# Transformer block with two FFNs, delta-rule and stick-breaking mixing, gated embedding

A Trainium2 kernel in Tile, and a series of changes to it. Each change is traced through the code, then its result is given.

The kernel runs the stages ffn1, mix, ffn2 and ple over 256 tokens of width 2048, held as two halves of 128. Weights arrive by DMA from `nc.sync` and are split into a high and a low float32r part, and `group` issues three matmuls per 128-row weight block and token half into PSUM banks. `project` copies its four 512-column results into `fs`, and `add` multiplies them by the diagonal `dg` on the tensor engine and adds them into the residual `hT`, unit by unit, as `prenorm` feeds the next group. Side work is written as generators on named lanes and as callbacks queued by `after`, both placed between the matmuls of the groups. The framework derives the semaphores from the order in which the code issues instructions and gives each tile its slot at its first write.

## The inputs

The reference program's inputs, by name, type and shape:

~~~text
x: float32 [1, 256, 2048]
p: float32 [1, 1, 256, 256]
ffn1_norm_pre: float32 [1, 2048]
ffn1_w_gate: float32 [1, 2048, 5632]
ffn1_w_up: float32 [1, 2048, 5632]
ffn1_w_down: float32 [1, 5632, 2048]
ffn1_norm_post: float32 [1, 2048]
mix_norm_pre: float32 [1, 2048]
w_in: float32 [1, 2048, 18464]
dn_conv_w: float32 [1, 4, 6144]
dn_A_log: float32 [1, 16]
dn_dt_bias: float32 [1, 16]
dn_out_norm: float32 [1, 128]
w_branch_dn: float32 [1, 2048, 2048]
w_branch_sb: float32 [1, 2048, 2048]
w_out: float32 [1, 2048, 2048]
mix_norm_post: float32 [1, 2048]
ffn2_norm_pre: float32 [1, 2048]
ffn2_w_gate: float32 [1, 2048, 5632]
ffn2_w_up: float32 [1, 2048, 5632]
ffn2_w_down: float32 [1, 5632, 2048]
ffn2_norm_post: float32 [1, 2048]
ple_norm_pre: float32 [1, 2048]
ple_w_gate: float32 [1, 2048, 2048]
ple_w_proj: float32 [1, 256, 2048]
ple_norm_post: float32 [1, 2048]
~~~

## The kernel

This version passes the check below. Parts that the changes do not touch are left out, as marked.

~~~python
from collections import deque
from contextlib import ExitStack
import numpy as np
import concourse.bass as bass
import concourse.tile as tile
from concourse import mybir
F32 = mybir.dt.float32
F32R = mybir.dt.float32r
I32 = mybir.dt.int32
AF = mybir.ActivationFunctionType
ALU = mybir.AluOpType
D = 2048
ENG = {mybir.EngineType.PE, mybir.EngineType.Activation, mybir.EngineType.DVE}
WIDE = 3
LEAD0, LEAD, SSQ, SKEW, TAIL = 3, 4, 11, 3, 5
BEHIND, KEEPS, KEEPD = 1, 2, 1
LAT = dict(a=0.3, c=0.3, d=0.3, s=3.0)
PEMAX, DEBT = 1.0, dict(a=1.0, c=1.2, d=1.2, s=1.2)
NX = 4
NST = 2
S = 256
FF = 5632
PLE = 256
EPS = 1e-6
KT = D // 128
QSCALE = 128.0 ** -0.5
CONSTS = ["ident", "tri", "sfx", "cm0", "cm1", "m1", "m2", "m4", "m8", "m16", "m32", "sbs", "ones", "sbm"]
def const_masks():
    i = np.arange(128)
    a, b = i[:, None], i[None, :]
    same = (a // 64) == (b // 64)
    t = {
# ... lines 33 to 44 left out
GAINS = ["ffn1_norm_pre", "ffn1_norm_post", "mix_norm_pre", "mix_norm_post", "ffn2_norm_pre", "ffn2_norm_post",
         "ple_norm_pre", "ple_norm_post"]
GCOL = {n: i * KT for i, n in enumerate(GAINS)}
C_HEAD = len(GAINS) * KT
C_CONV = C_HEAD + 1
C_AB = C_CONV + 48 * 4
NPAR = C_AB + 32
class Meter:
    def __init__(self, clocks, name, engine, price):
        self.clocks, self.name, self.engine, self.price = clocks, name, engine, price
    def __getattr__(self, op):
        fn = getattr(self.engine, op)
        def call(*a, **k):
            c = self.clocks
            c[self.name] = max(c[self.name], c["pe"]) + self.price(op, a, k)
            return fn(*a, **k)
        return call
def cols(x):
    return int(np.prod(x.shape[1:]))
def pe_price(op, a, k):
    if op == "transpose":
        return 0.115
    n = cols(a[2])
    return max(0.107, n / 2400) if a[2].dtype == F32R else 2 * max(0.107, n / 1200)
def dve_price(op, a, k):
    n = max(cols(x) for x in a[:2] if hasattr(x, "shape"))
    if op == "reciprocal":
        return 0.0062 * n
    return 0.064 + n / 960 + (0 if op == "tensor_tensor" else 0.066) + (0.127 if n < 64 else 0)
def act_price(op, a, k):
    return 0.06 + 0.0009 * cols(a[0]) if op == "activation" else 1.3
class Engines:
    def __init__(self, nc):
        self.nc = nc
        self.clocks = dict(pe=0.0, dve=0.0, act=0.0)
        self.tensor = Meter(self.clocks, "pe", nc.tensor, pe_price)
        self.vector = Meter(self.clocks, "dve", nc.vector, dve_price)
        self.scalar = Meter(self.clocks, "act", nc.scalar, act_price)
        self.sync, self.gpsimd = nc.sync, nc.gpsimd
class Block:
    def __init__(self, ctx, tc, a):
        self.tc, self.nc, self.a = tc, Engines(tc.nc), a
        self.clocks = self.nc.clocks
        mk = lambda name, bufs, **kw: ctx.enter_context(tc.tile_pool(name=name, bufs=bufs, **kw))
# ... lines 89 to 96 left out
        self.cst = self.cp.tile([128, len(CONSTS), 128], F32, name="cst")
        self.eps = self.cp.tile([128, 1], F32, name="eps")
        self.par = self.cp.tile([128, NPAR], F32, name="par")
# ... lines 100 to 108 left out
    def slot(self, name, dt=F32):
        return self.sl.tile([128, 1024], dt, name=name, tag="s4")
    def two(self, name):
        s = self.slot(name)
        return s[:, 0:512], s[:, 512:1024]
    def x2(self, name, dt=F32):
        return self.xp.tile([128, 512], dt, name=name, tag="x2")
    def bank(self, name):
        return self.pw.tile([128, 512], F32, name=name, tag="w")
    def gbank(self, name):
        return self.pg.tile([128, 512], F32, name=name, tag="g")
    def gbanks(self, name):
        return [self.gbank(f"{name}{t}") for t in range(2)]
    def small(self, shape, name, dt=F32, bufs=None):
        return self.sm.tile(shape, dt, name=name, bufs=bufs)
    def plan(self, ap, n):
        for i in range(n):
            self.halfq += [(len(self.queue), o) for o in range(0, ap.shape[2], 1024)]
            self.queue.append(ap[i])
    def _load(self):
        i = self.loaded
        ap = self.queue[i]
        w = ap.shape[1]
        t = self.wr.tile([128, 2048], F32, name=f"wraw{i}", tag="wraw")
        for o in range(0, w, 1024 if i == 0 else w):
            self.nc.sync.dma_start(t[:, o:min(w, o + (1024 if i == 0 else w))], ap[:, o:min(w, o + (1024 if i == 0 else w))])
        self.raw[i] = t
        self.loaded += 1
    def _split(self, wide):
# ... lines 138 to 144 left out
        else:
            hi = self.wh.tile([128, 1024], F32R, name=f"whi{i}_{o}", tag="whi")
            lo = self.wh.tile([128, 1024], F32R, name=f"wlo{i}_{o}", tag="wlo")
# ... lines 148 to 152 left out
    def half(self):
        if self.last is not None:
            self.release(self.last)
        self.last = self.used
        return self.take()
    def take(self):
        i = self.used
        self.used += 1
        while self.loaded < min(self.halfq[i][0] + 3, len(self.queue)):
            self._load()
        while self.free and self.split < len(self.halfq):
            self._split(self.free.pop(0))
        while self.rests and self.rests[0][0] <= i:
            self.rests.pop(0)[2]()
        return self.halves.pop(i)
    def release(self, i):
        if not self.kind[i] or self.boost:
            self.free.append(self.kind[i])
        while self.free and self.split < len(self.halfq):
            self._split(self.free.pop(0))
    def presplit(self):
        if self.split < len(self.halfq):
            while self.loaded < min(self.halfq[self.split][0] + 1, len(self.queue)):
                self._load()
            self._split(True)
    def after(self, n, fn):
        self.later.append((self.now + n, fn))
    def lane(self, name, gen):
        self.lanes.setdefault(name, [0.0, deque(), name[0]])[1].append(gen)
    def _advance(self, ln):
# ... lines 183 to 192 left out
    def pump(self):
# ... lines 194 to 202 left out
        while c["pe"] - t0 < PEMAX:
# ... lines 204 to 208 left out
            else:
                return
    def drain(self, *names):
        while any(self.lanes[n][1] for n in names if n in self.lanes):
            for n in names:
                if n in self.lanes and self.lanes[n][1]:
                    self._advance(self.lanes[n])
    def keep(self, n, *names):
        while any(len(self.lanes[k][1]) > n for k in names if k in self.lanes):
            for k in names:
                if k in self.lanes and len(self.lanes[k][1]) > n:
                    self._advance(self.lanes[k])
    def flush(self):
        while self.later:
            due, self.later = sorted(self.later, key=lambda x: x[0]), []
            for _, f in due:
                f()
    def group(self, hi, lo, nk, ps, wide=0, first=0, last=0, hook=None):
        nc = self.nc
        def mm(k, t, j, whv, wlv):
            nc.tensor.matmul(ps[t], hi(k, t), whv[:, j, :], start=k == 0, stop=False)
            nc.tensor.matmul(ps[t], hi(k, t), wlv[:, j, :], start=False, stop=False)
            nc.tensor.matmul(ps[t], lo(k, t), whv[:, j, :], start=False, stop=k == nk - 1)
        view = lambda w: w.rearrange("p (k c) -> p k c", c=512)
        def run(c0, n, begin):
            if self.last is not None:
                self.release(self.last)
                self.last = None
            held = []
            ws = []
            for i in range(n):
                held.append(self.used)
                ws.append(self.take())
            for t in range(2):
                for i, (wh, wl) in enumerate(ws):
                    for j in range(2):
                        mm(c0 + 2 * i + j, t, j, view(wh), view(wl))
                    self.pump()
                    if begin and t == 0 and self.held:
                        self.release(self.held.pop(0))
                    if hook:
                        hook(t, i)
            while begin and self.held:
                self.release(self.held.pop(0))
            self.held += held
        if first:
            run(0, first, True)
        lim = nk - 2 * last
        for c0 in range(2 * first, lim, 2):
            wh, wl = self.half()
            while self.held:
                self.release(self.held.pop(0))
            n = (lim - 2 - c0) // 2
            self.boost = n < 2 * wide
            if self.boost and n % 2 == 0:
                self.presplit()
            order = [(j, t) for j in range(2) for t in range(2)]
            if c0 >= nk - 2:
                order = [(j, t) for t in range(2) for j in range(2)]
            for n, (j, t) in enumerate(order):
                mm(c0 + j, t, j, view(wh), view(wl))
                if n % 2 == 1:
                    self.pump()
        if last:
            run(lim, last, False)
        self.boost = False
    def pick(self, tiles):
        return lambda k, t: tiles[k // 4][:, (k % 4) * 256 + t * 128:(k % 4) * 256 + t * 128 + 128]
    def u_group(self, ps, **kw):
        hi = self.pick(self.uhi)
        def ready(k, t):
            i = self.where[k, t]
            lead = LEAD0 if i < len(self.units) - KT else LEAD if i < 4 else LEAD + 2
            while self.fed < min(i + lead, len(self.units)):
                self.feed()
            return hi(k, t)
        first = SKEW if self.skewed else 0
        self.skewed = False
        self.group(ready, self.pick(self.ulo), KT, ps, first=first, **kw)
    def feed(self):
        next(self.feeder)
        self.fed += 1
    def split_in(self, ps, hi, lo, t):
        pv = ps.rearrange("p (j t) -> p j t", t=128)
        sl = slice(t * 128, t * 128 + 128)
        hv = hi.rearrange("p (j t) -> p j t", t=256)[:, :, sl]
        lv = lo.rearrange("p (j t) -> p j t", t=256)[:, :, sl]
        self.nc.scalar.activation(hv, pv, AF.Copy)
        self.nc.vector.tensor_tensor(lv, pv, hv.bitcast(F32), ALU.subtract)
    def turn4(self, src, name):
        ps = self.bank(name)
        for j in range(4):
            self.nc.tensor.transpose(out=ps[:, j * 128:j * 128 + 128], in_=src[:, j * 128:j * 128 + 128],
                                     identity=self.c["ident"])
        return ps
    def rsqrt(self, v, n, out):
        for _ in self.rsqrt_steps(v, n, out):
            pass
    def rsqrt_steps(self, v, n, y):
        nc = self.nc
        it = self.small([128, n], "rsi", I32)
        w = self.small([128, n], "rsw")
        nv = self.small([128, n], "rsn")
        nc.vector.tensor_scalar(it, v.bitcast(I32), 1, None, ALU.logical_shift_right)
        nc.vector.tensor_scalar(nv, v, -0.5, None, ALU.mult)
        nc.vector.tensor_scalar(y.bitcast(I32), it, -1.0, float(0x5F3759DF), ALU.mult, ALU.add)
        for _ in range(3):
            nc.vector.tensor_tensor(w, y, y, ALU.mult)
            nc.vector.tensor_tensor(w, w, nv, ALU.mult)
            nc.vector.scalar_tensor_tensor(y, w, 1.5, y, ALU.add, ALU.mult)
            yield 0
    def prenorm(self, hT, gname, tag, add=None, delay=0):
        nc = self.nc
        self.uhi = [self.slot(f"uhi_{tag}{q}", F32R) for q in range(4)]
        self.ulo = [self.slot(f"ulo_{tag}{q}", F32R) for q in range(4)]
        g0 = GCOL[gname]
        n = 2 * SKEW if add else 0
        self.units = [(k, (t,)) for t in range(2) for k in range(n)] + [(k, (0, 1)) for k in range(n, KT)]
        self.where = {(k, t): i for i, (k, ts) in enumerate(self.units) for t in ts}
        def feeder():
            behind = []
            for k, ts in self.units:
                q, j = divmod(k, 4)
                sl = slice(j * 256 + ts[0] * 128, j * 256 + ts[-1] * 128 + 128)
                g = self.par[:, g0 + k:g0 + k + 1]
                if add:
                    add(k, ts)
                h = hT[q][:, sl]
                hi, lo = self.uhi[q][:, sl], self.ulo[q][:, sl]
                nc.scalar.activation(hi, h, AF.Copy, scale=g)
                if len(behind) == 2:
                    behind.pop(0)()
                behind.append(lambda a=lo, h=h, g=g, b=hi: nc.vector.scalar_tensor_tensor(
                    a, h, g, b.bitcast(F32), ALU.mult, ALU.subtract))
                if (k, ts) == self.units[-1]:
                    for f in behind:
                        f()
                yield
        self.feeder, self.fed = feeder(), 0
        self.skewed = bool(add)
        for _ in range(n or LEAD):
            self.feed()
        acc = self.slot(f"ssq_{tag}")
        def part(q):
            assert self.fed > self.where[4 * q + 3, 1]
            sq = self.slot(f"sq_{tag}{q}")
            nc.scalar.activation(sq, hT[q], AF.Square)
            nc.vector.tensor_reduce(acc[:, q * 256:q * 256 + 256], sq.rearrange("p (j t) -> p t j", t=256), mybir.AxisListType.X, ALU.add)
        tot = self.small([128, 256], "ssqt", bufs=1)
        v = self.small([128, 2], "vn")
        def total():
            nc.vector.tensor_reduce(tot, acc.rearrange("p (q t) -> p t q", t=256), mybir.AxisListType.X, ALU.add)
        def rows():
            ps = self.bank(f"pss_{tag}")
            for t in range(2):
                nc.tensor.matmul(ps[:, t * 128:t * 128 + 128], tot[:, t * 128:t * 128 + 128], self.c["ones"], start=True, stop=True)
            nc.vector.tensor_scalar(v, ps[:, 0:129:128], 1.0 / D, EPS, ALU.mult, ALU.add)
            self.rsqrt(v, 2, out=rstd)
            self.normed = True
            for f in self.waiting:
                f()
        self.normed, self.waiting = False, []
        rstd = self.small([128, 2], "rstd", bufs=2)
        self.rstd = rstd
        for q in range(4):
            self.after(SSQ + delay + 2 * q, lambda q=q: part(q))
        self.after(SSQ + delay + 8, total)
        self.after(SSQ + delay + 10, rows)
    def scaled(self, fn):
        if self.normed:
            fn()
        else:
            self.waiting.append(fn)
    def ffn(self, hT, tag, post, nxt, fill=None):
        nc = self.nc
        ng = FF // 512
# ... lines 385 to 401 left out
            def epi(g=g, ms=ms, hi=hi, lo=lo):
                ps = [self.turn4(ms[t], f"pt_{tag}{g}{t}") for t in range(2)]
                for t in range(2):
                    self.split_in(ps[t], hi, lo, t)
# ... lines 406 to 409 left out
    def project(self, hi, lo, nk, hT, tag, post, half, nxt, fill=None):
# ... lines 411 to 416 left out
        def square(cg, t):
            junk = self.x2(f"jk_{tag}{cg}{t}")
            nc.scalar.activation(junk, pf[t], AF.Square, accum_out=st[t][:, cg:cg + 1])
        def copy(cg, t):
            nc.vector.tensor_copy(fs[cg][:, t * 512:t * 512 + 512], pf[t])
        def factor(t):
            v = self.small([128, 1], "vp")
            nc.vector.tensor_reduce(v, st[t], mybir.AxisListType.X, ALU.add)
            r = self.post_rows(v, self.post_root(v))
            nc.vector.tensor_scalar(dg[t], self.c["ident"], r, half, ALU.mult, ALU.mult)
        state = {}
        def add(k, ts):
            q, j = divmod(k, 4)
            n = 4 // len(ts)
            if k % n == 0:
                state["b"] = self.bank(f"prow_{tag}{k}{ts[0]}")
                state["k"] = k
                for i in range(min(n, 2 * SKEW - k) if len(ts) == 1 else n):
                    for m, t in enumerate(ts):
                        nc.tensor.matmul(state["b"][:, (i * len(ts) + m) * 128:(i * len(ts) + m) * 128 + 128],
                                         fs[q][:, t * 512 + (j + i) * 128:t * 512 + (j + i) * 128 + 128],
                                         dg[t], start=True, stop=True)
            w = 128 * len(ts)
            h = hT[q][:, j * 256 + ts[0] * 128:j * 256 + ts[0] * 128 + w]
            o = (k - state["k"]) * w
            nc.vector.scalar_tensor_tensor(h, state["b"][:, o:o + w], self.par[:, g0 + k:g0 + k + 1], h, ALU.mult, ALU.add)
        def hook(t, i):
            if t == 0 and i == SKEW - 1:
                square(3, 0)
                factor(0)
            if t == 1 and i == SKEW - 2:
                self.prenorm(hT, nxt, tag + "x", add, 1)
        for cg in range(4):
            if cg == 3 and fill:
                fill()
            pf = self.gbanks(f"pf_{tag}{cg}")
            if cg < 3:
# ... lines 454 to 456 left out
                for t in range(2):
                    copy(cg, t)
            else:
                self.group(hi, lo, nk, pf, wide=WIDE, last=SKEW, hook=hook)
            if cg == 2:
                nc.scalar.preload_act_table_set("sqrt_and_others")
        square(3, 1)
        factor(1)
        for t in range(2):
            self.after(2 + t, lambda t=t: copy(3, t))
    def post_root(self, v):
        nc = self.nc
        s = self.small([128, cols(v)], "vs")
        nc.scalar.activation(s, v, AF.Sqrt, scale=1.0 / D, bias=self.eps)
        nc.vector.tensor_scalar(v, v, -0.5 / D, -0.5 * EPS, ALU.mult, ALU.add)
        return s
    def post_rows(self, v, s):
        nc = self.nc
        w, r = (self.small([128, cols(v)], n) for n in ("vw", "vr"))
        nc.vector.reciprocal(r, s)
        nc.vector.tensor_tensor(w, r, r, ALU.mult)
        nc.vector.tensor_tensor(w, w, v, ALU.mult)
        nc.vector.scalar_tensor_tensor(r, w, 1.5, r, ALU.add, ALU.mult)
        return r
    def mixer(self, hT, tag):
# ... lines 482 to 485 left out
        for hg in range(4):
# ... lines 487 to 492 left out
                def conv(pt=pt, y=y, i=i, hg=hg):
                    x = self.rows(pt, f"dn{hg}{i}")
                    self.lane("a", self.conv(x, y, 16 * i + 4 * hg, f"dn{hg}{i}"))
                    if hg == 0 and i == 0:
                        self.lane("a", self.decays())
# ... lines 498 to 501 left out
            for t in range(2):
                nc.scalar.activation(z[:, t * 512:t * 512 + 512], pz[t], AF.Silu, scale=self.rstd[:, t:t + 1])
            self.lane("a", self.silus(qkv, z, hg))
        for hg in range(4):
            qk = []
            for i in range(2):
# ... lines 508 to 510 left out
                x = self.rows(pt, f"sb{hg}{i}")
                self.lane("a", self.plain(x, y, QSCALE if i == 0 else 1.0, f"sb{hg}{i}"))
                qk.append(y)
            pv = self.gbanks(f"pv{hg}")
            self.u_group(pv)
            v = self.slot(f"sv{hg}")
            for t in range(2):
                nc.scalar.activation(v[:, t * 512:t * 512 + 512], pv[t], AF.Copy, scale=self.rstd[:, t:t + 1])
            self.osb.append(self.slot(f"osb{hg}"))
            self.lane("a", self.sticks(hg, *qk, v))
        merged = [self.slot(f"mg{q}") for q in range(4)]
        mhi, mlo = [], []
        nrstd = self.small([128, 2], "nrstd", bufs=1)
        nc.vector.tensor_scalar(nrstd, self.rstd, -1.0, None, ALU.mult)
        for br in range(2):
            for cg in range(4):
                if cg == 0:
                    self.drain("a", "c", "d0", "d1", *[f"s{i}" for i in range(NST) if br])
                    bhi = [self.slot(f"bh{br}{q}", F32R) for q in range(4)]
                    blo = [self.slot(f"bl{br}{q}", F32R) for q in range(4)]
                    self.lane("a", self.split_all(self.osb if br else self.odn, bhi, blo))
                pgt = self.gbanks(f"pgt{br}{cg}")
                self.u_group(pgt)
                sg = []
                for t in range(2):
                    x = self.x2(f"sg{br}{cg}{t}")
                    if br == 0:
                        nc.scalar.activation(x, pgt[t], AF.Exp, scale=nrstd[:, t:t + 1])
                        nc.scalar.activation(x, x, AF.Ln, bias=self.c["ones"][:, 0:1])
                        nc.scalar.activation(x, x, AF.Exp, scale=-1.0)
                    else:
                        nc.scalar.activation(x, pgt[t], AF.Sigmoid, scale=self.rstd[:, t:t + 1])
                    sg.append(x)
                if cg == 0:
                    self.drain("a")
                pb = self.gbanks(f"pb{br}{cg}")
                self.group(self.pick(bhi), self.pick(blo), KT, pb)
                for t in range(2):
                    m = merged[cg][:, t * 512:t * 512 + 512]
                    if br == 0:
                        nc.vector.tensor_tensor(m, pb[t], sg[t], ALU.mult)
                    else:
                        nc.vector.tensor_tensor(sg[t], pb[t], sg[t], ALU.mult)
                        nc.vector.tensor_tensor(m, m, sg[t], ALU.add)
# ... lines 555 to 557 left out
                    def epi(cg=cg):
                        for t in range(2):
                            ps = self.turn4(merged[cg][:, t * 512:t * 512 + 512], f"pm{cg}{t}")
                            self.split_in(ps, mhi[cg], mlo[cg], t)
                    self.after(2, epi)
        self.project(self.pick(mhi), self.pick(mlo), KT, hT, tag, "mix_norm_post", 1.0, "ffn2_norm_pre")
    def split_all(self, src, hi, lo):
        nc = self.nc
        for q in range(4):
            nc.scalar.activation(hi[q], src[q], AF.Copy)
            nc.vector.tensor_tensor(lo[q], src[q], hi[q].bitcast(F32), ALU.subtract)
            yield 1
    def rows(self, pt, name):
        x = []
        self.keep(BEHIND, "a")
        for t in range(2):
            y = self.x2(f"{name}x{t}")
            self.nc.scalar.activation(y, pt[t], AF.Copy, scale=self.rstd[:, t:t + 1])
            x.append(y)
        return x
    def pair(self, x, i, name):
        b = self.bank(f"{name}b{i}")
        for h in range(2):
            for t in range(2):
                o = h * 256 + t * 128
                self.nc.tensor.transpose(out=b[:, o:o + 128], in_=x[t][:, (2 * i + h) * 128:(2 * i + h) * 128 + 128],
                                         identity=self.c["ident"])
        return b
# ... lines 586 to 601 left out
    def silus(self, qkv, z, hg):
        nc = self.nc
        for y in qkv:
            nc.scalar.activation(y, y, AF.Silu)
            yield 1
        if hg == 3:
            nc.scalar.preload_act_table_set("natural_log_exp_and_others")
        self.delta(hg, *qkv, z)
    def plain(self, x, y, scale, name):
        for i in range(2):
            b = self.pair(x, i, name)
            self.nc.scalar.activation(y[:, i * 512:i * 512 + 512], b, AF.Copy, scale=scale)
            yield 1
    def decays(self):
# ... lines 616 to 635 left out
        x = self.cp.tile([128, 2, 32], F32, name="bax")
# ... lines 637 to 640 left out
        mk = lambda n: self.cp.tile([128, 2, 16], F32, name=n)
        beta, sp, e, l1 = mk("beta"), mk("sp"), mk("e"), mk("l1")
        gw = self.cp.tile([128, 128], F32, name="gw")
# ... lines 644 to 660 left out
        egl = self.cp.tile([128, 2, 2, 16], F32, name="egl")
# ... lines 662 to 673 left out
        for i in range(2):
            nc.scalar.activation(f(egl[:, i]), pc[:, 256 + 128 * i:288 + 128 * i], AF.Exp)
        self.dn = dict(beta=beta, gc=gc, egc=egc, esf=esf, egl=egl)
        yield 1
    def log1p(self, out, e, n):
        nc = self.nc
        w = self.small(list(e.shape), n + "w", bufs=1)
        m = self.small(list(e.shape), n + "m", bufs=1)
        nc.vector.tensor_scalar(w, e, 1.0, None, ALU.add)
        nc.scalar.activation(out, w, AF.Ln)
        nc.vector.tensor_scalar(w, w, 1.0, None, ALU.subtract)
        nc.vector.tensor_scalar(m, w, 0.0, None, ALU.is_equal)
        nc.vector.tensor_tensor(out, out, m, ALU.add)
        nc.vector.tensor_tensor(w, w, m, ALU.add)
        nc.vector.reciprocal(w, w)
        nc.vector.tensor_tensor(out, out, w, ALU.mult)
        nc.vector.tensor_tensor(out, out, e, ALU.mult)
    def delta(self, hg, q, k, v, z):
        self.odn.append(self.slot(f"odn{hg}"))
        s = dict(hg=hg, q=q, k=k, v=v, z=z, ready=False, done=False, out=self.odn[hg])
        self.keep(KEEPD, "c", "d0", "d1")
        self.lane("c", self.factors(s))
        self.lane("d0", self.chain(s, 0))
        self.lane("d1", self.chain(s, 1))
    def factors(self, s):
        nc, c, dn, hg = self.nc, self.c, self.dn, s["hg"]
        n0 = f"d{hg}"
        hs = slice(4 * hg, 4 * hg + 4)
        H = lambda x, h: x[:, h * 128:h * 128 + 128]
        vv = self.small([128, 16], "dvv")
        s["ktok"], s["ms"] = zip(*(self.two(f"{n0}{t}ktok") for t in range(2)))
        for w, src in enumerate((s["q"], s["k"])):
            for t in range(2):
                pt = self.bank(f"{n0}tk{w}{t}")
                for h in range(4):
                    nc.tensor.transpose(out=H(pt, h), in_=src[:, h * 256 + t * 128:h * 256 + t * 128 + 128],
                                        identity=c["ident"])
                sq = self.x2(f"{n0}sq{w}{t}")
                nc.scalar.activation(sq, pt, AF.Square)
                if w == 1:
                    nc.vector.tensor_copy(s["ktok"][t], pt)
                nc.vector.tensor_reduce(vv[:, (w * 2 + t) * 4:(w * 2 + t) * 4 + 4],
                                        sq.rearrange("p (h c) -> p h c", c=128), mybir.AxisListType.X, ALU.add)
                yield 1
        nc.vector.tensor_scalar(vv, vv, EPS, None, ALU.add)
        rr = self.small([128, 16], "drr")
        yield from self.rsqrt_steps(vv, 16, rr)
        f3 = lambda n: self.small([128, 2, 4], n)
        r3 = rr.rearrange("p (w t h) -> p w t h", w=2, t=2)
        rqs, ik, rb, c2 = f3("rqs"), f3("ik"), f3("rb"), f3("c2")
        nc.vector.tensor_scalar(rqs, r3[:, 0], QSCALE, None, ALU.mult)
        nc.vector.tensor_tensor(ik, r3[:, 1], vv.rearrange("p (w t h) -> p w t h", w=2, t=2)[:, 1], ALU.mult)
        nc.vector.tensor_tensor(rb, r3[:, 1], r3[:, 1], ALU.mult)
        nc.vector.tensor_tensor(rb, rb, dn["beta"][:, :, hs], ALU.mult)
        nc.vector.tensor_tensor(c2, rb, dn["esf"][:, :, hs], ALU.mult)
        s.update(rqs=rqs, ik=ik, rb=rb, c2=c2, ready=True)
        yield 1
    def chain(self, s, t):
        nc, c, dn, hg = self.nc, self.c, self.dn, s["hg"]
        while not s["ready"]:
            yield None
        ident, tri = c["ident"], c["tri"]
        n = f"d{hg}{t}"
# ... lines 737 to 741 left out
        H = lambda x, h: x[:, h * 128:h * 128 + 128]
        F = lambda x, h: x[:, h * 256 + t * 128:h * 256 + t * 128 + 128]
# ... lines 744 to 748 left out
        def each(ps, lhs, rhs):
            for h in range(4):
                nc.tensor.matmul(H(ps, h), lhs(h), rhs(h), start=True, stop=True)
            return ps
        nc.sync.dma_start(v4(qg), self.a["rows"].rearrange("(t h) c -> t h c", t=2)[t, hs, :].partition_broadcast(128))
        yield 3.0
        for h in range(4):
            nc.vector.tensor_scalar(H(at, h), H(qg, h), one(dn["gc"], h), 0.0, ALU.subtract, ALU.min)
        nc.scalar.activation(qg, qg, AF.Exp)
        nc.scalar.activation(at, at, AF.Exp)
        yield 0
        nc.vector.tensor_tensor(v4(qg), v4(qg), q.rearrange("p (h c) -> p h c", c=256)[:, :, cs], ALU.mult)
        nc.vector.tensor_tensor(v4(at), v4(at), b4(tri), ALU.mult)
        yield 1
        p = each(self.bank(f"{n}kk"), lambda h: F(k, h), lambda h: F(k, h))
        for h in range(4):
            nc.vector.scalar_tensor_tensor(H(mt, h), H(p, h), rb[:, t, h:h + 1], H(at, h), ALU.mult, ALU.mult)
        yield 0
        nc.vector.tensor_tensor(v4(R), v4(mt), b4(c["m1"]), ALU.mult)
        nc.vector.tensor_tensor(v4(R), b4(ident), v4(R), ALU.subtract)
        yield 1
        p = each(self.bank(f"{n}kq"), lambda h: F(k, h), lambda h: F(q, h))
        for h in range(4):
            nc.vector.scalar_tensor_tensor(H(at, h), H(p, h), rb[:, t, h:h + 1], H(at, h), ALU.mult, ALU.mult)
        yield 1
        p = self.turn4(R, f"{n}T1")
        nc.scalar.activation(T, p, AF.Copy)
        nc.vector.tensor_tensor(v4(ms), v4(mt), b4(c["m2"]), ALU.mult)
        yield 2
        for m in (2, 4, 8, 16, 32):
            p = each(self.bank(f"{n}z{m}"), lambda h: H(ms, h), lambda h: H(T, h))
            nc.scalar.activation(Z, p, AF.Copy)
            yield 2
            if m < 32:
# ... lines 783 to 785 left out
                p = self.turn4(T, f"{n}tr{m}")
                nc.scalar.activation(R, p, AF.Copy)
                nc.vector.tensor_tensor(v4(ms), v4(mt), b4(c[f"m{2 * m}"]), ALU.mult)
                yield 2
            else:
                p = each(self.bank(f"{n}dt{m}"), lambda h: H(Z, h), lambda h: H(R, h))
                nc.vector.tensor_tensor(R, R, p, ALU.subtract)
                yield 1
        kbg, vb, nw = T, Z, ms
        nc.vector.tensor_tensor(v4(kbg), v4(kg), col(dn["egc"][:, t, hs]), ALU.mult)
        p = self.bank(f"{n}tv")
        for h in range(4):
            nc.tensor.transpose(out=H(p, h), in_=F(v, h), identity=ident)
        yield 0
        nc.vector.tensor_tensor(v4(vb), v4(p), col(s["ik"][:, t, :]), ALU.mult)
        nc.vector.tensor_tensor(v4(kg), v4(kg), col(s["c2"][:, t, :]), ALU.mult)
        yield 2
        p = each(self.bank(f"{n}w"), lambda h: H(kbg, h), lambda h: H(R, h))
        nc.scalar.activation(nw, p, AF.Copy)
        yield 1
        p = each(self.bank(f"{n}u"), lambda h: H(R, h), lambda h: H(vb, h))
        nc.scalar.activation(vn, p, AF.Copy)
        yield 2
        if t == 0:
            s["st"] = T, Z
        while t == 1 and not s["done"]:
            yield None
        po = self.bank(f"{n}o")
        for i in range(2):
            cn = 2 * t + i
            rs = slice(64 * i, 64 * i + 64)
            cols = lambda x, h: x[:, h * 128 + 64 * i:h * 128 + 64 * i + 64]
            old, new = s["st"][(cn + 1) % 2], s["st"][cn % 2]
            if cn:
                p = self.bank(f"{n}ws{i}")
# ... lines 821 to 829 left out
            if cn < 3:
# ... lines 831 to 833 left out
                if cn == 0:
                    nc.scalar.activation(new, p, AF.Copy)
                else:
                    for h in range(4):
                        nc.vector.scalar_tensor_tensor(H(new, h), H(old, h), dn["egl"][:, i, t, 4 * hg + h:4 * hg + h + 1],
# ... lines 839 to 842 left out
        if t == 1:
            for h in range(4):
                nc.tensor.matmul(H(po, h), H(at, h), H(vn, h), start=False, stop=h == 3)
        y = nw
        so = self.small([128, 4], "so")
        for h in range(4):
            nc.scalar.activation(H(y, h), H(po, h), AF.Square, scale=rqs[:, t, h:h + 1], accum_out=so[:, h:h + 1])
        yield 1
        nc.vector.tensor_scalar(so, so, 1.0 / 128, EPS, ALU.mult, ALU.add)
        ro = self.small([128, 4], "dro")
        yield from self.rsqrt_steps(so, 4, ro)
        nc.vector.tensor_tensor(ro, ro, rqs[:, t, :], ALU.mult)
        for h in range(4):
            nc.vector.scalar_tensor_tensor(H(y, h), H(po, h), ro[:, h:h + 1],
                                           z[:, t * 512 + h * 128:t * 512 + h * 128 + 128], ALU.mult, ALU.mult)
        yield 3
        p = self.turn4(y, f"{n}py")
        nc.scalar.activation(s["out"].rearrange("p (h c) -> p h c", c=256)[:, :, cs], v4(p), AF.Copy,
                             scale=self.par[:, C_HEAD:C_HEAD + 1])
        yield 1
    def sticks(self, hg, q, k, v):
        self.keep(KEEPS, *[f"s{i}" for i in range(NST)])
        for h in range(4):
            self.lane(f"s{h % NST}", self.stick(hg, h, q, k, v))
        yield 0
    def stick(self, hg, h, q, k, v):
        nc, c = self.nc, self.c
        d3 = lambda x: x[:, 0:384].rearrange("p (b c) -> p b c", c=128)[:, 0:3:2, :]
        mask = c["sbm"].unsqueeze(1).broadcast_to([128, 2, 128])
        n = f"s{hg}{h}"
        o = h * 256
        l, p = self.two(f"{n}lp")
        w = slice(0, 384)
        pz = self.bank(f"{n}z")
        nc.tensor.matmul(pz[:, 0:256], k[:, o:o + 128], q[:, o:o + 256], start=True, stop=True)
        nc.tensor.matmul(pz[:, 256:384], k[:, o + 128:o + 256], q[:, o + 128:o + 256], start=True, stop=True)
        nc.scalar.activation(l[:, w], pz[:, w], AF.Abs)
        nc.scalar.activation(l[:, w], l[:, w], AF.Exp, scale=-1.0)
        nc.scalar.activation(l[:, w], l[:, w], AF.Ln, bias=c["ones"][:, 0:1])
        yield 0
        nc.vector.scalar_tensor_tensor(p[:, w], pz[:, w], 0.0, l[:, w], ALU.max, ALU.add)
        nc.vector.scalar_tensor_tensor(l[:, w], pz[:, w], 0.0, l[:, w], ALU.min, ALU.subtract)
        nc.vector.tensor_tensor(d3(p), d3(p), mask, ALU.mult)
        yield 3
        pb = self.bank(f"{n}b")
        nc.tensor.matmul(pb[:, 0:256], c["sbs"], p[:, 0:256], start=True, stop=False)
        nc.tensor.matmul(pb[:, 128:256], c["ones"], p[:, 256:384], start=False, stop=True)
        nc.tensor.matmul(pb[:, 256:384], c["sbs"], p[:, 256:384], start=True, stop=True)
        nc.vector.tensor_tensor(l[:, w], l[:, w], pb[:, w], ALU.subtract)
        nc.scalar.activation(l[:, w], l[:, w], AF.Exp)
        nc.vector.tensor_tensor(d3(l), d3(l), mask, ALU.mult)
        yield 2
        po = self.bank(f"{n}o")
        vh = lambda t: v[:, t * 512 + h * 128:t * 512 + h * 128 + 128]
        nc.tensor.matmul(po[:, 0:256], vh(0), l[:, 0:256], start=True, stop=False)
        nc.tensor.matmul(po[:, 128:256], vh(1), l[:, 256:384], start=False, stop=True)
        nc.scalar.activation(self.osb[hg][:, o:o + 256], po[:, 0:256], AF.Copy)
        yield 1
    def embed_in(self):
# ... lines 902 to 906 left out
        def parts():
            nc.scalar.activation(self.ph, pT, AF.Copy)
            nc.vector.tensor_tensor(self.pl, pT, self.ph.bitcast(F32), ALU.subtract)
        self.after(16, parts)
        self.emb = [self.slot(f"emb{cg}") for cg in range(4)]
    def embed(self, cg):
        pk = lambda x: (lambda k, t: x[:, k * 256 + t * 128:k * 256 + t * 128 + 128])
        pp = [self.bank(f"lp{cg}{t}") for t in range(2)]
        self.group(pk(self.ph), pk(self.pl), 2, pp)
        e = self.emb[cg]
        self.after(7, lambda: [self.nc.scalar.activation(e[:, t * 512:t * 512 + 512], pp[t], AF.Copy) for t in range(2)])
    def ple(self, hT, tag):
        nc, a = self.nc, self.a
        gb = [self.slot(f"gb{i}") for i in range(2)]
        for i in range(2):
            nc.sync.dma_start(gb[i], a["gpost"][:, i * 1024:i * 1024 + 1024].partition_broadcast(128))
        fs = [self.slot(f"lf{cg}") for cg in range(4)]
        hs = [self.slot(f"htok{cg}") for cg in range(4)]
        st = [self.small([128, 4], f"ss{t}", bufs=1) for t in range(2)]
        def turn(cg, t):
            b = self.bank(f"pht{cg}{t}")
            for j in range(4):
                nc.tensor.transpose(out=b[:, j * 128:j * 128 + 128],
                                    in_=hT[cg][:, j * 256 + t * 128:j * 256 + t * 128 + 128], identity=self.c["ident"])
            nc.scalar.activation(hs[cg][:, t * 512:t * 512 + 512], b, AF.Copy)
        def gate(cg, t, pgt):
            e = self.emb[cg][:, t * 512:t * 512 + 512]
            x = self.x2(f"gt_{tag}{cg}{t}")
            y = fs[cg][:, t * 512:t * 512 + 512]
            nc.scalar.activation(x, pgt[t], AF.Sigmoid, scale=self.rstd[:, t:t + 1])
            if cg == 3 and t == 1:
                nc.scalar.preload_act_table_set("sqrt_and_others")
            def rest():
                nc.vector.tensor_tensor(x, x, e, ALU.mult)
                nc.scalar.activation(e, x, AF.Square, accum_out=st[t][:, cg:cg + 1])
                nc.vector.tensor_tensor(y, x, gb[cg // 2][:, cg % 2 * 512:cg % 2 * 512 + 512], ALU.mult)
            if cg == 3:
                rest()
            else:
                self.after(1 + 2 * t, rest)
        def out(t):
            gate(3, t, pgt)
            v = self.small([128, 1], "lv")
            nc.vector.tensor_reduce(v, st[t], mybir.AxisListType.X, ALU.add)
            if t:
                r = self.post_rows(v, self.post_root(v))
            else:
                nc.vector.tensor_scalar(v, v, 1.0 / D, EPS, ALU.mult, ALU.add)
                r = self.small([128, 1], "lr")
                self.rsqrt(v, 1, r)
            for cg in range(4):
                x = slice(t * 512, t * 512 + 512)
                nc.vector.scalar_tensor_tensor(hs[cg][:, x], fs[cg][:, x], r, hs[cg][:, x], ALU.mult, ALU.add)
                nc.sync.dma_start(a["out"][t, cg], hs[cg][:, x])
        for cg in range(4):
            if cg:
                self.embed(cg)
            for i, (q, t) in enumerate([(q, t) for q in ([], [0, 1], [2, 3], [])[cg] for t in range(2)]):
                self.after(9 + 2 * i, lambda q=q, t=t: turn(q, t))
            pgt = self.gbanks(f"lg{cg}")
            if cg < 3:
                self.u_group(pgt)
                self.scaled(lambda cg=cg, pgt=pgt: [gate(cg, t, pgt) for t in range(2)])
            else:
                self.u_group(pgt, wide=TAIL - 3, last=TAIL, hook=lambda t, i: out(t) if i == TAIL - 1 else None)
    def start(self):
        nc, a = self.nc, self.a
# ... lines 974 to 985 left out
        self.ea = self.cp.tile([128, 16], F32, name="ea")
# ... lines 987 to 1036 left out
def pack_w(w):
    k, n = w.shape
    return np.ascontiguousarray(w.reshape(k // 512, 4, 128, n // 512, 512).transpose(3, 0, 2, 1, 4)).reshape(
        n // 512, k // 512, 128, 2048)
def pack_x(x):
    return np.ascontiguousarray(x.reshape(2, 128, 4, 4, 128).transpose(2, 4, 3, 0, 1)).reshape(4, 128, 1024)
# ... lines 1043 to 1063 left out
def build(arrays, stages):
    import concourse.bacc as bacc
    nc = bacc.Bacc("TRN2", target_bir_lowering=False, num_devices=1)
    ins = {k: nc.dram_tensor(f"in_{k}", v.shape, mybir.dt.from_np(v.dtype), kind="ExternalInput").ap() for k, v in arrays.items()}
    ins["out"] = nc.dram_tensor("out_0", (2, 4, 128, 512), F32, kind="ExternalOutput").ap()
    ins["rows"] = nc.dram_tensor("rows", (32, 128), F32, kind="Internal").ap()
# ... lines 1070 to 1074 left out
def unpack(o):
    return np.ascontiguousarray(o.transpose(0, 2, 1, 3)).reshape(S, D)
STAGES = ("ffn1", "mix", "ffn2", "ple")
def kernel(**inputs):
    from concourse.bass_utils import run_bass_kernel_spmd
    arrays = pack(inputs)
    nc = build(arrays, STAGES)
    r = run_bass_kernel_spmd(nc, [{f"in_{k}": v for k, v in arrays.items()}], core_ids=[0])
    return unpack(r.results[0]["out_0"])[None]
~~~

## The check

Each version is built for the chip and then run in the instruction-level simulator with its race detector on. The run must end, and the outputs must be finite and agree with the reference within bounds. A version can fail by a data race (a PSUM bank conflict among them), a semaphore race, a deadlock, NaN or inf, wrong values, a read of memory that it has not written, or a refusal by the build. The simulator fills memory that was never written with NaN and refuses most reads of bytes that still belong to an earlier tile. Tile gives a tile its slot at its first write; tiles of one tag take their slots in the order in which the code first writes them, while other ready work may be reordered; a deadlock over slots is found when the kernel is built.

## Change 1, to the kernel above

~~~diff
--- before.py
+++ after.py
@@ -462,8 +462,7 @@
                 nc.scalar.preload_act_table_set("sqrt_and_others")
         square(3, 1)
         factor(1)
-        for t in range(2):
-            self.after(2 + t, lambda t=t: copy(3, t))
+        copy(3, 1)
     def post_root(self, v):
         nc = self.nc
         s = self.small([128, cols(v)], "vs")
@@ -525,7 +524,7 @@
         for br in range(2):
             for cg in range(4):
                 if cg == 0:
-                    self.drain("a", "c", "d0", "d1", *[f"s{i}" for i in range(NST) if br])
+                    self.drain("a", "d0", "d1", *[f"s{i}" for i in range(NST) if br])
                     bhi = [self.slot(f"bh{br}{q}", F32R) for q in range(4)]
                     blo = [self.slot(f"bl{br}{q}", F32R) for q in range(4)]
                     self.lane("a", self.split_all(self.osb if br else self.odn, bhi, blo))
~~~

The change replaces the two deferred copies of the last column group in `project` with one immediate `copy(3, 1)`, and it takes lane `c` out of the `drain` call in `mixer`. Two things are to be checked: whether both token halves of `fs[3]` are written before the matmuls in `add` read them, and whether `factors` sets `s["ready"]` for every `chain` that `drain` advances.

`copy(cg, t)` writes `fs[cg][:, t * 512:t * 512 + 512]` from `pf[t]`. For `cg` 0 to 2 the loop calls it for both `t`. For `cg == 3` the `else` branch only runs `self.group(..., last=SKEW, hook=hook)`, and `hook` calls `square(3, 0)`, `factor(0)` and `self.prenorm`. The deleted loop wrote both halves of `fs[3]`; the new `copy(3, 1)` writes columns 512 to 1023 alone.

`add` reads the other half too. Its units for k 6 to 15 carry `ts` of `(0, 1)`, so at k = 12 it has q = 3 and j = 0, and its first matmul, with i = 0 and m = 0, reads `fs[3][:, 0:128]`. The slot was given at the write of the upper half. The lower bytes still belong to an earlier tile, and the simulator refuses the read after ffn1's `project`. A chip would add stale numbers into `hT[3]`.

`delta` still names `c` in `self.keep(KEEPD, "c", "d0", "d1")`. The shorter `drain` changes which generators it advances and writes nothing into `fs[3]`.

Verdict: it reads memory that it has not written, or goes out of bounds.

Result: the version read memory that it had not written, or went out of bounds.

~~~text
RuntimeError: Attempt to read data for sbuf tensor f_ffn13_3477 (id: 550) accessed memory that's potentially conflicting with
  - hlo_ffn13_1367 (line 110, 
~~~

## Change 2, to the kernel above

~~~diff
--- before.py
+++ after.py
@@ -12,7 +12,7 @@
 D = 2048
 ENG = {mybir.EngineType.PE, mybir.EngineType.Activation, mybir.EngineType.DVE}
 WIDE = 3
-LEAD0, LEAD, SSQ, SKEW, TAIL = 3, 4, 11, 3, 5
+LEAD, SSQ, SKEW, TAIL = 4, 11, 3, 3
 BEHIND, KEEPS, KEEPD = 1, 2, 1
 LAT = dict(a=0.3, c=0.3, d=0.3, s=3.0)
 PEMAX, DEBT = 1.0, dict(a=1.0, c=1.2, d=1.2, s=1.2)
@@ -278,12 +278,10 @@
         hi = self.pick(self.uhi)
         def ready(k, t):
             i = self.where[k, t]
-            lead = LEAD0 if i < len(self.units) - KT else LEAD if i < 4 else LEAD + 2
-            while self.fed < min(i + lead, len(self.units)):
+            while self.fed < min(i + (LEAD if i < 4 else LEAD + 2), len(self.units)):
                 self.feed()
             return hi(k, t)
-        first = SKEW if self.skewed else 0
-        self.skewed = False
+        first = 0 if self.fed > LEAD or self.plain_start else SKEW
         self.group(ready, self.pick(self.ulo), KT, ps, first=first, **kw)
     def feed(self):
         next(self.feeder)
@@ -345,8 +343,8 @@
                         f()
                 yield
         self.feeder, self.fed = feeder(), 0
-        self.skewed = bool(add)
-        for _ in range(n or LEAD):
+        self.plain_start = not add
+        for _ in range(LEAD):
             self.feed()
         acc = self.slot(f"ssq_{tag}")
         def part(q):
@@ -444,6 +442,7 @@
             if t == 0 and i == SKEW - 1:
                 square(3, 0)
                 factor(0)
+                copy(3, 0)
             if t == 1 and i == SKEW - 2:
                 self.prenorm(hT, nxt, tag + "x", add, 1)
         for cg in range(4):
@@ -914,7 +913,7 @@
         pp = [self.bank(f"lp{cg}{t}") for t in range(2)]
         self.group(pk(self.ph), pk(self.pl), 2, pp)
         e = self.emb[cg]
-        self.after(7, lambda: [self.nc.scalar.activation(e[:, t * 512:t * 512 + 512], pp[t], AF.Copy) for t in range(2)])
+        self.after(4, lambda: [self.nc.scalar.activation(e[:, t * 512:t * 512 + 512], pp[t], AF.Copy) for t in range(2)])
     def ple(self, hT, tag):
         nc, a = self.nc, self.a
         gb = [self.slot(f"gb{i}") for i in range(2)]
@@ -930,20 +929,14 @@
                                     in_=hT[cg][:, j * 256 + t * 128:j * 256 + t * 128 + 128], identity=self.c["ident"])
             nc.scalar.activation(hs[cg][:, t * 512:t * 512 + 512], b, AF.Copy)
         def gate(cg, t, pgt):
-            e = self.emb[cg][:, t * 512:t * 512 + 512]
-            x = self.x2(f"gt_{tag}{cg}{t}")
-            y = fs[cg][:, t * 512:t * 512 + 512]
+            x = fs[cg][:, t * 512:t * 512 + 512]
+            junk = self.x2(f"jk_{tag}{cg}{t}")
             nc.scalar.activation(x, pgt[t], AF.Sigmoid, scale=self.rstd[:, t:t + 1])
             if cg == 3 and t == 1:
                 nc.scalar.preload_act_table_set("sqrt_and_others")
-            def rest():
-                nc.vector.tensor_tensor(x, x, e, ALU.mult)
-                nc.scalar.activation(e, x, AF.Square, accum_out=st[t][:, cg:cg + 1])
-                nc.vector.tensor_tensor(y, x, gb[cg // 2][:, cg % 2 * 512:cg % 2 * 512 + 512], ALU.mult)
-            if cg == 3:
-                rest()
-            else:
-                self.after(1 + 2 * t, rest)
+            nc.vector.tensor_tensor(x, x, self.emb[cg][:, t * 512:t * 512 + 512], ALU.mult)
+            nc.scalar.activation(junk, x, AF.Square, accum_out=st[t][:, cg:cg + 1])
+            nc.vector.tensor_tensor(x, x, gb[cg // 2][:, cg % 2 * 512:cg % 2 * 512 + 512], ALU.mult)
         def out(t):
             gate(3, t, pgt)
             v = self.small([128, 1], "lv")
@@ -962,7 +955,7 @@
             if cg:
                 self.embed(cg)
             for i, (q, t) in enumerate([(q, t) for q in ([], [0, 1], [2, 3], [])[cg] for t in range(2)]):
-                self.after(9 + 2 * i, lambda q=q, t=t: turn(q, t))
+                self.after(8 + 2 * i, lambda q=q, t=t: turn(q, t))
             pgt = self.gbanks(f"lg{cg}")
             if cg < 3:
                 self.u_group(pgt)
~~~

The change simplifies the feeding of `u_group`, shortens `TAIL`, adds `copy(3, 0)` to `hook`, retimes `embed` and `turn`, and makes `gate` work in `fs` without deferral. Two things are to be checked: whether the test on `self.fed` and `plain_start` selects the skewed start only for the first group after `project`, and whether each half of `emb[cg]` is written before `gate` reads it.

`prenorm` sets `plain_start = not add` and feeds `LEAD`, 4 units. After `project` the first `u_group` finds `self.fed > LEAD` false and `plain_start` false, so it takes `SKEW`. There are 22 units, 12 single-half ones and 10 for k 6 to 15. `ready` at k = 15 has i = 21 and brings `fed` to 22, so later groups take 0; without `add`, `plain_start` gives 0. `ready` brings `fed` to at least i + 4 or to the last unit, `behind` delays `lo` by two and the last unit empties it, so both operands of unit i precede its matmuls.

One lambda in `embed` writes both halves of `e`. Below `cg` 3 its delay falls from 7 to 4, while the earliest read, formerly `rest` at delay 1, becomes immediate: the gap grows by two. At `cg` 3 the read was already immediate; `out(0)` now follows 10 + 3 calls of `pump` instead of 6 + 5, so the gap grows there too.

`copy(3, 0)` follows the `stop` matmul of `pf[0]`, and both deferred copies remain. The copy opens `fs[3]` inside the group, but the four units that `prenorm` feeds there open two slots where six opened three.

Verdict: it passes the check.

Result: the version passed the check.

## Change 3, on top of change 2

~~~diff
--- before.py
+++ after.py
@@ -442,7 +442,6 @@
             if t == 0 and i == SKEW - 1:
                 square(3, 0)
                 factor(0)
-                copy(3, 0)
             if t == 1 and i == SKEW - 2:
                 self.prenorm(hT, nxt, tag + "x", add, 1)
         for cg in range(4):
@@ -461,8 +460,7 @@
                 nc.scalar.preload_act_table_set("sqrt_and_others")
         square(3, 1)
         factor(1)
-        for t in range(2):
-            self.after(2 + t, lambda t=t: copy(3, t))
+        copy(3, 1)
     def post_root(self, v):
         nc = self.nc
         s = self.small([128, cols(v)], "vs")
~~~

The change removes `copy(3, 0)` from `hook` and replaces the two deferred copies at the end of `project` with one immediate `copy(3, 1)`. Two things are to be checked: whether `copy(3, 1)` follows the last matmul into `pf[1]`, and whether some instruction writes each token half of `fs[3]` before the matmuls in `add` read it.

The group for `cg == 3` ends with `run(lim, last, False)`, where `last` is `SKEW`, 3, and `lim` is nk - 6. It goes through t = 0 and then t = 1, and the matmul at t = 1, i = 2, j = 1 has k = nk - 1 and sets `stop`. `copy(3, 1)` stands after `self.group`, so the framework makes it wait for that matmul. This place holds.

The version it starts from wrote columns 0 to 511 of `fs[3]` by `copy(3, 0)` in `hook` and again by the deferred loop at t = 0. Both calls are deleted, and `copy(3, 1)` writes columns 512 to 1023. In the next `u_group`, `ready(7, 0)` has i = 13 and feeds up to 19 units. Unit 18 is k = 12 with `ts` of `(0, 1)`, so q = 3, j = 0, and the first matmul in `add` reads `fs[3][:, 0:128]`.

Those bytes lie in a slot opened by the upper half's write and still belong to an earlier tile. The simulator refuses this read; a chip would carry stale values into `hT[3]`.

Verdict: it reads memory that it has not written, or goes out of bounds.

Result: the version read memory that it had not written, or went out of bounds.

~~~text
RuntimeError: Attempt to read data for sbuf tensor f_ffn13_3477 (id: 550) accessed memory that's potentially conflicting with
  - hhi_ffn13_1366 (line 110, 
~~~
